# Same-token score term in the HGRN2 mixer: elementwise product plus ones-matmul in place of blockwise query-key matmuls, with the order of score steps, PSUM banks and the `diag` build rearranged

A Trainium2 kernel in raw Bass, reviewed for correctness before it was run.

## The reference

~~~python
import jax, jax.numpy as jnp
from jax import lax
import numpy as np
D_MODEL = 1024
BATCH = 1
SEQ = 256
DEPTH = 1
DEC_BATCH = 1
DEC_SEQ = 1024
PAST_LEN = 256
GRID_W = 64
N_DIR = 2
HG_WIDTH = 512
HG_HEADS = 4
HG_DK = 128
HG_DV = HG_WIDTH // HG_HEADS
HG_CHUNK = 16
LRU_WIDTH = 512
LRU_BLOCKS = 8
LRU_BLOCK = LRU_WIDTH // LRU_BLOCKS
LRU_C = 8.0
CONV_W = 4
CONV_LEFT = 2
D_FF = 4 * D_MODEL
EPS = 1e-6
POS_BASE = 10000.0
HG_QF = N_DIR * HG_HEADS * HG_DK
SPLITS = (HG_QF, 2 * HG_QF, 2 * HG_QF + HG_WIDTH, 2 * HG_QF + 2 * HG_WIDTH,
          2 * HG_QF + 2 * HG_WIDTH + LRU_WIDTH)
IN_COLS = 2 * HG_QF + 2 * HG_WIDTH + 2 * LRU_WIDTH
MIX_WIDTH = HG_WIDTH + LRU_WIDTH
kernel_name = "hybrid_hgrn2_rglru_diffusion_step"
def rms_norm(x, gain):
    xf = x.astype(jnp.float32)
    y = xf * lax.rsqrt(jnp.mean(xf * xf, axis=-1, keepdims=True) + EPS)
    return (y * gain.astype(jnp.float32)).astype(x.dtype)
def grid_pos_embed(n_tok, dtype):
    rows = n_tok // GRID_W
    rr, cc = jnp.meshgrid(jnp.arange(rows), jnp.arange(GRID_W), indexing='ij')
    quarter = D_MODEL // 4
    omega = 1.0 / (POS_BASE ** (jnp.arange(quarter, dtype=jnp.float32) / quarter))
    def emb(pos):
        ang = pos.reshape(-1, 1).astype(jnp.float32) * omega
        return jnp.concatenate([jnp.sin(ang), jnp.cos(ang)], axis=-1)
    return jnp.concatenate([emb(rr), emb(cc)], axis=-1).astype(dtype)
def hgrn2_chunkwise(q, logf, v, s0):
    B, T, H, K = q.shape
    C = HG_CHUNK
    N = T // C
    k = -jnp.expm1(logf)
    qc, kc, vc, lf = [a.reshape(B, N, C, H, -1) for a in (q, k, v, logf)]
    b = jnp.cumsum(lf, axis=2)
    mask = jnp.tril(jnp.ones((C, C), dtype=bool))[None, None, :, :, None, None]
    rel = b[:, :, :, None] - b[:, :, None, :]
    decay = jnp.where(mask, jnp.exp(jnp.minimum(rel, 0.0)), 0.0)
    attn = jnp.einsum('bnthk,bnshk,bntshk->bnhts', qc, kc, decay)
    o_intra = jnp.einsum('bnhts,bnshv->bnthv', attn, vc)
    b_last = b[:, :, -1]
    k_dec = kc * jnp.exp(b_last[:, :, None] - b)
    d_state = jnp.einsum('bnshk,bnshv->bnhkv', k_dec, vc)
    chunk_decay = jnp.exp(b_last)
    def step(s, inp):
        dec, ds = inp
        return dec[..., None] * s + ds, s
    s_fin, s_in = lax.scan(step, s0, (jnp.moveaxis(chunk_decay, 1, 0),
                                      jnp.moveaxis(d_state, 1, 0)))
    s_in = jnp.moveaxis(s_in, 0, 1)
    o_inter = jnp.einsum('bnthk,bnhkv->bnthv', qc * jnp.exp(b), s_in)
    return (o_intra + o_inter).reshape(B, T, H, -1), s_fin
def block_diag(x, w, bias):
    xb = x.reshape(x.shape[0], x.shape[1], LRU_BLOCKS, LRU_BLOCK)
    return jnp.einsum('btnd,nde->btne', xb, w).reshape(x.shape) + bias
def rglru_scan(x, wa, ba, wx, bx, lam, h0):
    r = jax.nn.sigmoid(block_diag(x, wa, ba))
    i = jax.nn.sigmoid(block_diag(x, wx, bx))
    log_a = -LRU_C * r * jax.nn.softplus(-lam)
    a = jnp.exp(log_a)
    u = jnp.sqrt(-jnp.expm1(2.0 * log_a)) * (i * x)
    u = u.at[:, 0].add(a[:, 0] * h0)
    def comb(left, right):
        a1, b1 = left
        a2, b2 = right
        return a1 * a2, a2 * b1 + b2
    _, h = lax.associative_scan(comb, (a, u), axis=1)
    return h, h[:, -1]
def dwconv_centred(x, w, bias):
    T = x.shape[1]
    xp = jnp.pad(x, ((0, 0), (CONV_LEFT, CONV_W - 1 - CONV_LEFT), (0, 0)))
    out = bias
    for j in range(CONV_W):
        out = out + xp[:, j:j + T] * w[j]
    return out
def mixer(h, p, l, hg_s0, lru_s0):
    f32 = jnp.float32
    B, T, _ = h.shape
    proj = h @ p['w_in'][l]
    hq, hf, hi, hgate, lx, lg = jnp.split(proj, SPLITS, axis=-1)
    q = jax.nn.silu(hq.astype(f32)).reshape(B, T, N_DIR, HG_HEADS, HG_DK)
    lb = jnp.cumsum(jax.nn.softmax(p['hg_lb_logits'].astype(f32), axis=0), axis=0)[l]
    fz = hf.astype(f32).reshape(B, T, N_DIR, HG_HEADS, HG_DK)
    logf = jnp.log(lb + (1.0 - lb) * jax.nn.sigmoid(fz))
    v = hi.astype(f32).reshape(B, T, HG_HEADS, HG_DV)
    o_f, s_f = hgrn2_chunkwise(q[:, :, 0], logf[:, :, 0], v, hg_s0[:, 0])
    o_b, s_b = hgrn2_chunkwise(jnp.flip(q[:, :, 1], 1), jnp.flip(logf[:, :, 1], 1),
                               jnp.flip(v, 1), hg_s0[:, 1])
    o = o_f + jnp.flip(o_b, 1)
    o = rms_norm(o, p['hg_norm_gain'][l]) * jax.nn.silu(hgate.astype(f32)).reshape(B, T, HG_HEADS, HG_DV)
    hg_out = o.reshape(B, T, HG_WIDTH)
    xc = dwconv_centred(lx.astype(f32), p['conv_w'][l].astype(f32), p['conv_b'][l].astype(f32))
    h_f, e_f = rglru_scan(xc, p['lru_wa'][l, 0].astype(f32), p['lru_ba'][l, 0].astype(f32),
                          p['lru_wx'][l, 0].astype(f32), p['lru_bx'][l, 0].astype(f32),
                          p['lru_lambda'][l, 0].astype(f32), lru_s0[:, 0])
    h_b, e_b = rglru_scan(jnp.flip(xc, 1), p['lru_wa'][l, 1].astype(f32), p['lru_ba'][l, 1].astype(f32),
                          p['lru_wx'][l, 1].astype(f32), p['lru_bx'][l, 1].astype(f32),
                          p['lru_lambda'][l, 1].astype(f32), lru_s0[:, 1])
    lru_out = (h_f + jnp.flip(h_b, 1)) * jax.nn.gelu(lg.astype(f32))
    mix = jnp.concatenate([hg_out, lru_out], axis=-1).astype(h.dtype) @ p['w_out'][l]
    return mix, jnp.stack([s_f, s_b], axis=1), jnp.stack([e_f, e_b], axis=1)
def run_trunk(x, cond, p, hg_init, lru_init):
    hg_fin, lru_fin = [], []
    for l in range(DEPTH):
        m = (jax.nn.silu(cond.astype(jnp.float32)) @ p['w_ada'][l].astype(jnp.float32)
             + p['b_ada'][l].astype(jnp.float32))[:, None, :].astype(x.dtype)
        sh1, sc1, g1, sh2, sc2, g2 = jnp.split(m, 6, axis=-1)
        h = rms_norm(x, p['norm1_gain'][l]) * (1.0 + sc1) + sh1
        mix, s_hg, s_lru = mixer(h, p, l, hg_init[:, l].astype(jnp.float32),
                                 lru_init[:, l].astype(jnp.float32))
        x = x + g1 * mix
        h = rms_norm(x, p['norm2_gain'][l]) * (1.0 + sc2) + sh2
        ff = jnp.square(jax.nn.relu(h @ p['w_ff1'][l])) @ p['w_ff2'][l]
        x = x + g2 * ff
        hg_fin.append(s_hg)
        lru_fin.append(s_lru)
    y = rms_norm(x, p['final_gain'])
    return y, jnp.stack(hg_fin, axis=1), jnp.stack(lru_fin, axis=1)
def setup_inputs(seed: int = 0) -> dict:
    key = jax.random.key(seed)
    ks = jax.random.split(key, 26)
    def nrm(k, shape, s):
        return jax.random.normal(k, shape, jnp.float32) * s
    a8 = jax.random.uniform(ks[20], (DEPTH, N_DIR, LRU_WIDTH), jnp.float32, minval=0.9, maxval=0.999)
    a = a8 ** (1.0 / LRU_C)
    lam = jnp.log(a) - jnp.log1p(-a)
    return {
        'x_prompt': nrm(ks[0], (BATCH, SEQ, D_MODEL), 1.0),
        'x_sample': nrm(ks[1], (DEC_BATCH, DEC_SEQ, D_MODEL), 1.0),
        'c': nrm(ks[2], (DEC_BATCH, D_MODEL), 1.0),
        'state_hgrn': nrm(ks[3], (DEC_BATCH, DEPTH, N_DIR, HG_HEADS, HG_DK, HG_DV), 0.3),
        'state_rglru': nrm(ks[4], (DEC_BATCH, DEPTH, N_DIR, LRU_WIDTH), 0.5),
        'c_ctx': nrm(ks[5], (D_MODEL,), 1.0),
        'w_ada': nrm(ks[6], (DEPTH, D_MODEL, 6 * D_MODEL), 0.5 * D_MODEL ** -0.5),
        'b_ada': nrm(ks[7], (DEPTH, 6 * D_MODEL), 0.02),
        'norm1_gain': 1.0 + nrm(ks[8], (DEPTH, D_MODEL), 0.02),
        'norm2_gain': 1.0 + nrm(ks[9], (DEPTH, D_MODEL), 0.02),
        'w_in': nrm(ks[10], (DEPTH, D_MODEL, IN_COLS), D_MODEL ** -0.5),
        'hg_lb_logits': nrm(ks[11], (DEPTH + 1, N_DIR, HG_HEADS, HG_DK), 0.5),
        'hg_norm_gain': 1.0 + nrm(ks[12], (DEPTH, HG_HEADS, HG_DV), 0.02),
        'conv_w': nrm(ks[13], (DEPTH, CONV_W, LRU_WIDTH), CONV_W ** -0.5),
        'conv_b': nrm(ks[14], (DEPTH, LRU_WIDTH), 0.02),
        'lru_wa': nrm(ks[15], (DEPTH, N_DIR, LRU_BLOCKS, LRU_BLOCK, LRU_BLOCK), LRU_BLOCK ** -0.5),
        'lru_ba': nrm(ks[16], (DEPTH, N_DIR, LRU_WIDTH), 0.02),
        'lru_wx': nrm(ks[17], (DEPTH, N_DIR, LRU_BLOCKS, LRU_BLOCK, LRU_BLOCK), LRU_BLOCK ** -0.5),
        'lru_bx': nrm(ks[18], (DEPTH, N_DIR, LRU_WIDTH), 0.02),
        'lru_lambda': lam,
        'w_out': nrm(ks[21], (DEPTH, MIX_WIDTH, D_MODEL), MIX_WIDTH ** -0.5),
        'w_ff1': nrm(ks[22], (DEPTH, D_MODEL, D_FF), D_MODEL ** -0.5),
        'w_ff2': nrm(ks[23], (DEPTH, D_FF, D_MODEL), D_FF ** -0.5),
        'final_gain': 1.0 + nrm(ks[24], (D_MODEL,), 0.02),
    }
def reference(x_prompt, x_sample, c, state_hgrn, state_rglru, c_ctx, w_ada, b_ada,
              norm1_gain, norm2_gain, w_in, hg_lb_logits, hg_norm_gain, conv_w, conv_b,
              lru_wa, lru_ba, lru_wx, lru_bx, lru_lambda, w_out, w_ff1, w_ff2, final_gain):
    p = {'w_ada': w_ada, 'b_ada': b_ada, 'norm1_gain': norm1_gain, 'norm2_gain': norm2_gain,
         'w_in': w_in, 'hg_lb_logits': hg_lb_logits, 'hg_norm_gain': hg_norm_gain,
         'conv_w': conv_w, 'conv_b': conv_b, 'lru_wa': lru_wa, 'lru_ba': lru_ba,
         'lru_wx': lru_wx, 'lru_bx': lru_bx, 'lru_lambda': lru_lambda, 'w_out': w_out,
         'w_ff1': w_ff1, 'w_ff2': w_ff2, 'final_gain': final_gain}
    bp = x_prompt.shape[0]
    hg_zero = jnp.zeros((bp, DEPTH, N_DIR, HG_HEADS, HG_DK, HG_DV), jnp.float32)
    lru_zero = jnp.zeros((bp, DEPTH, N_DIR, LRU_WIDTH), jnp.float32)
    y_prompt, hg_ctx, lru_ctx = run_trunk(x_prompt, c_ctx[None, :], p, hg_zero, lru_zero)
    new_state_hgrn = hg_ctx.astype(x_prompt.dtype)
    new_state_rglru = lru_ctx.astype(x_prompt.dtype)
    xs = x_sample + grid_pos_embed(x_sample.shape[1], x_sample.dtype)[None]
    y_sample, _, _ = run_trunk(xs, c, p, state_hgrn, state_rglru)
    return (y_prompt, y_sample, new_state_hgrn, new_state_rglru)
_drawn_inputs = setup_inputs
def setup_inputs(seed=0):
    import zlib
    import numpy as np
    out = dict(_drawn_inputs(seed))
    spreads = {}
    factors = {'state_hgrn': 64.0,
     'state_rglru': 3.594,
     'norm1_gain': 3.32,
     'norm2_gain': 18.345,
     'hg_norm_gain': 23.437,
     'lru_ba': 21.96,
     'lru_bx': 8.0,
     'final_gain': 24.529}
    for name, (base, spread) in spreads.items():
        noise = np.random.default_rng([zlib.crc32(name.encode()), seed]).standard_normal(out[name].shape)
        drawn = base * np.exp(spread * noise) if base else spread * noise
        out[name] = __import__('jax').numpy.asarray(drawn.astype(out[name].dtype))
    for name, factor in factors.items():
        out[name] = (out[name] * factor).astype(out[name].dtype)
    return out
~~~

## The kernel before

This version passed the check below.

Parts that the change does not touch are left out, as marked.

~~~python
import concourse.bass as bass
from concourse import mybir
from contextlib import ExitStack
F32 = mybir.dt.float32
F32R = mybir.dt.float32r
I32 = mybir.dt.int32
ALU = mybir.AluOpType
ACT = mybir.ActivationFunctionType
P = 128
D_MODEL = 1024
CTX, LAT = 256, 1024
TOKENS = CTX + LAT
GRID_W = 64
KT = D_MODEL // P
IN_BLOCKS, FF_BLOCKS, ADA_BLOCKS = 32, 32, 48
HEADS, DIRS = 4, 2
CHUNKS = TOKENS // P
CTX_CHUNKS = CTX // P
EPS = 1e-6
LRU_C = 8.0
CONV_LEFT = 2
TOK_BLOCKS = ((0, 256), (256, 512), (768, 512))
SEGS = ((0, CTX, 0), (CTX, LAT, 1))
GROUPS = ((0, 2), (2, 4), (6, 4))
T_F0, T_F1, T_GATE, T_Q0, T_Q1, T_V, T_LX, T_LG = range(8)
SPILLED = {T_F0: 0, T_F1: 0, T_GATE: 1, T_LG: 1}
PER_HEAD = 8
VEC = {}
# ... lines 29 to 33 left out
NVEC = _at
LEVELS = 7
MASKED = 5
MASKS = 1 + MASKED
POS_COLS = 4 * (LAT // GRID_W) + 4 * GRID_W
KB = 1024
BASE = 16512
AREA = BASE + 3328
# ... lines 42 to 60 left out
REST = 2 * P
def condition_rows(nc, g, bank, tile, k, n):
# ... lines 63 to 65 left out
    return last
def turned_rows(bank, at_col, blocks):
    return bank[:, at_col:at_col + blocks * P].rearrange("p (b j r) -> p j b r", b=blocks, j=4)[:, :, :, 0:2]
def modulation_add(nc, g, bank, at_col, first_block, blocks):
    n = 4 * blocks
    return nc.vector.tensor_tensor(
# ... lines 72 to 76 left out
def modulation_and_input(nc, g, a):
    ctx = ExitStack()
    with ctx:
        sem = lambda n: ctx.enter_context(nc.semaphore(n))
# ... lines 81 to 97 left out
        PAIRS_OF_BANKS = ((0, 1), (2, 3), (6, 7))
        banks = lambda c: [g.bank[b] for b in PAIRS_OF_BANKS[c % 3]]
        EARLY_CHUNKS = 6
        PARTS, SUM_BANKS = ((0, EARLY_CHUNKS), (EARLY_CHUNKS, CHUNKS)), (5, 2)
# ... lines 102 to 160 left out
        def _(pe):
            def turn(c):
# ... lines 163 to 168 left out
                last.then_inc(turned, 1)
            def sums(c):
                pe.wait_ge(added, c + 1)
                part = int(c >= EARLY_CHUNKS)
# ... lines 173 to 217 left out
        def _(dve):
            nc.vector.memset(g.ones[:, :], 1.0).then_inc(g.constants_ready, 1)
            nc.vector.memset(g.eps[:, :], EPS).then_inc(setup, 1)
            nc.vector.memset(rows[:, :], 0.0).then_inc(zeroed, 1)
            nc.vector.memset(g.mod_rows[:, :], 0.0).then_inc(zeroed, 1)
            def move(c):
# ... lines 224 to 231 left out
                for r in range(2):
                    row = 2 * (c - CTX_CHUNKS) + r
                    nc.vector.tensor_tensor(
                        x[:, 0:4, c * P + r * GRID_W:c * P + (r + 1) * GRID_W],
                        low[:, :].rearrange("p (f t) -> p f t", f=4)[:, :, r * GRID_W:(r + 1) * GRID_W],
                        pos_r[:, :, row:row + 1].broadcast_to([P, 4, GRID_W]), ALU.add).then_inc(moved, 1)
                nc.vector.tensor_tensor(
                    x[:, 4:8, at_c].rearrange("p f (r c) -> p f r c", r=2),
                    high[:, :].rearrange("p (f r c) -> p f r c", f=4, r=2),
                    pos_c[:, :, :].unsqueeze(2).broadcast_to([P, 4, 2, GRID_W]), ALU.add).then_inc(moved, 1)
            def invert(part):
                c0, c1 = PARTS[part]
# ... lines 244 to 275 left out
class FirstNorm:
    SHIFT = slice(CTX, CTX + 2)
    CONDITION_AFTER, ROWS_AFTER, TURN_AFTER = 1, 5, 6
    ROW_BANK = 7
# ... lines 280 to 370 left out
def split_weights(nc, act, dve, i, s, ring):
    if act is not None:
# ... lines 373 to 375 left out
        nc.scalar.activation(ring.hi[:, s, :], ring.raw[:, s, :], ACT.Copy).then_inc(ring.hi_ready[s], 1)
    if dve is not None:
        dve.wait_ge(ring.hi_ready[s], i + 1)
        nc.vector.tensor_tensor(ring.lo[:, s, :], ring.raw[:, s, :], ring.hi[:, s, :].bitcast(F32),
                                ALU.subtract).then_inc(ring.lo_ready[s], 1)
class Ring:
    def __init__(self, nc, name, kb, sem=None, raw_slots=2):
        if sem is not None:
            two = lambda n: [sem(f"{name}{n}{s}") for s in range(2)]
            self.raw_in, self.hi_ready, self.lo_ready, self.used = (
                two(n) for n in ("raw_in", "hi_ready", "lo_ready", "used"))
        self.raw = at(nc, name + "raw", [P, raw_slots, D_MODEL], F32, kb)
        kb += 4 * raw_slots
        self.hi = at(nc, name + "hi", [P, 2, D_MODEL], F32R, kb)
        self.lo = at(nc, name + "lo", [P, 2, D_MODEL], F32R, kb + 8)
SLOTS = 3 * PER_HEAD
LEAD = 4
(S_SELF, S_LEVELS, S_HALF32, S_HALF64, S_KEYS, S_ADD, S_ADD2, S_OUT, S_OUT2, S_SUM, S_SPREAD) = (
    0, 1, 6, 7, 8, 9, 10, 11, 12, 13, 14)
S_GATES = 15
S_SMALL = 8
S_TURN = S_LEVELS + 1
EARLY, LATE = (0, 1, 2, 4, 5, 6), (3, 7)
S_EARLY = LEAD
OUT_UNITS = 3 * KT
S_HEAD_SPLIT = S_GATES + 1
S_TILE_SPLIT = S_GATES + 7
S_LATE_WEIGHTS = S_GATES + 3
FIRST_BANKS = (0, 1, 3, 4, 5, 6)
MIX_BANKS = (3, 4, 5, 6, 7)
LATE_BANKS = (4, 5, 6, 7, 2)
STATE_ORDER = ((0, 0), (1, 0), (0, 1), (1, 2), (0, 2), (1, 1))
class Banks:
    def __init__(self, sem):
        uses = [("diag",)]
        for l in range(MASKED):
            if l + S_LEVELS == S_TURN:
                uses += [("vt", n) for n in range(3)]
            uses += [("level", l)]
        uses += [("half32",), ("half64", 0), ("half64", 1)]
        uses += [("kt", d, n) for d, n in STATE_ORDER] + [("ds", d, n) for d, n in STATE_ORDER]
        uses += [("out", n) for n in range(3)] + [("sum", n) for n in range(3)]
        uses += [("lru", d, ax, b) for d in range(DIRS) for ax in range(2) for b in range(3)]
        self.where, self.count = {}, dict.fromkeys(MIX_BANKS, 0)
        for i, name in enumerate(uses):
            b = MIX_BANKS[i % len(MIX_BANKS)]
            self.where[name] = (b, self.count[b])
            self.count[b] += 1
        self.full = {b: sem(f"bank_full{b}") for b in MIX_BANKS}
        self.free = {b: sem(f"bank_free{b}") for b in MIX_BANKS}
    def bank(self, name):
        return self.where[name][0]
# ... lines 428 to 436 left out
    def filled(self, ins, name):
        ins.then_inc(self.full[self.bank(name)], 1)
    def read(self, ins, name):
        ins.then_inc(self.free[self.bank(name)], 1)
def state_steps(d, n):
# ... lines 442 to 459 left out
STATE_STEPS = sum(len(state_steps(d, n)) - 1 for d, n in STATE_ORDER)
CONV_N = 7
SERIES = 8
SMALL_STEPS = 4 + 2 + 5 + (SERIES - 1) + 4
class FeedForward:
    SHIFT = slice(CTX, CTX + 2)
    HALF = LAT // 2
    PAIRS = FF_BLOCKS // 2
    QUARTER = TOKENS // 4
    SUM_BANK, SPREAD_BANKS = 3, (4, 3)
    CTX_BANKS, PLAIN_BANKS = (6, 7), ((0, 1), (2, 5))
    BANK_OF = {1: 3, 6: 4, 5: 0, 7: 1, 2: 2, 3: 5, 4: 6}
    CTX_BANK = 7
    S1, S3, S2, S4 = range(4)
    SLOT_ORDER = (S2, S1, S3, S4)
    UNITS = 3 * KT
    UNIT_BANKS = (3, 4, 7, 0)
    TURN_BANKS = ((1, 2), (5, 6))
    PER = UNITS // 4
    RING = 8
    SIZES = (2,) + (4,) * 7 + (2,)
    LAST_BLOCKS = (1, 2, 0)
# ... lines 482 to 655 left out
    def plain_pair(self, pe, late_added):
# ... lines 657 to 669 left out
        for k in range(KT):
# ... lines 671 to 687 left out
            if k in (3, 6):
                for j in (0, 1) if k == 3 else (2, 3):
# ... lines 690 to 692 left out
                    nc.tensor.matmul(g.bank[self.SPREAD_BANKS[j % 2]][:, 0:self.QUARTER],
                                     g.ident[:, 32 * j:32 * j + 1].broadcast_to([P, P]), self.rstd[:, :],
                                     start=True, stop=True).then_inc(self.spread, 1)
    def product_pair(self, pe, p, q):
        after_plain = first(p - 1)
# ... lines 698 to 711 left out
        if after_plain:
            pe.wait_ge(self.read[11], 1)
        else:
            pe.wait_ge(self.read[22], p)
        self.product(5, q).then_inc(self.full5, 1)
        self.context_product(pe, p, q, 1)
        pe.wait_ge(self.s_ready, summed + 3)
        if after_plain:
            pe.wait_ge(self.t_ready, 3)
            pe.wait_ge(self.read[12], 1)
        else:
            pe.wait_ge(self.u3_made, p - 1)
        self.product(7, q).then_inc(self.full7, 1)
        if after_plain:
            pe.wait_ge(self.read[21], 1)
        else:
            pe.wait_ge(self.read[11], p)
        self.product(2, q).then_inc(self.full2, 1)
        pe.wait_ge(self.s_ready, summed + 4)
        if after_plain:
            pe.wait_ge(self.read[22], 1)
        else:
            pe.wait_ge(self.read[12], p)
        self.product(3, q).then_inc(self.full3, 1)
        if after_plain:
            pe.wait_ge(self.t_ready, 4)
        else:
            pe.wait_ge(self.read[21], p)
        self.product(4, q).then_inc(self.full4, 1)
    def rstd_of(self, n):
# ... lines 742 to 748 left out
    def finish_block(self, dve, n, i, p, other):
        dve.wait_ge({2: self.full2, 3: self.full3, 4: self.full4, 5: self.full5}[i], p)
        self.nc.vector.tensor_tensor(self.c[n][:, :], self.bank(i)[:, :], other[:, :], ALU.add).then_inc(self.read[n], 1)
        dve.wait_ge(self.read[n], p + 1)
        self.nc.vector.tensor_tensor(self.c[n][:, :], self.c[n][:, :], self.rstd_of(n), ALU.mult).then_inc(self.scaled[n], 1)
    def free_block(self, dve, n, p):
# ... lines 755 to 829 left out
    def scalar_pair(self, act, p, q, last=False):
# ... lines 831 to 839 left out
        act.wait_ge(self.full1, p)
        act.wait_ge(self.read[11], p)
        nc.scalar.activation(self.p1[:, :], self.bank(1)[:, :], ACT.Copy).then_inc(self.p1_copied, 1)
        self.context_relu(act, p, q, 0)
# ... lines 844 to 899 left out
    def load_x(self, sp, i):
        sp.dma_start(self.x[:, i, :], self.g.x_scratch[:, i * TOKENS:(i + 1) * TOKENS]).then_inc(self.x_back[i], 16)
    def load_hidden(self, sp, f, slot):
        sp.dma_start(self.hid[slot][0][:, :], self.g.hidden[ds(f), :, :].rearrange("a p n -> p (a n)")
# ... lines 904 to 929 left out
    FIRST_TILES, LAST_TILES = ((0, 0, 0), (1, 1, 0)), ((30, 6, 3), (31, 7, 3))
# ... lines 931 to 958 left out
    def sync(self, sp):
# ... lines 960 to 968 left out
        def group(g, tiles, following):
# ... lines 970 to 977 left out
            if first(g):
                sp.dma_start(self.gain[:, :], a["final_gain"].broadcast_to([P, D_MODEL])).then_inc(self.gain_in, 16)
        self.over_groups(sp, group)
        for i, c in enumerate(self.y_order()):
# ... lines 982 to 986 left out
    def scalar(self, act):
# ... lines 988 to 1026 left out
        for n in (11, 12, 21, 22):
            act.wait_ge(self.read[n], 1)
            self.relu_after(act, n, 0, 0)
        self.over_pairs(act, lambda p, q, end=False: self.scalar_pair(act, p, q, end))
# ... lines 1031 to 1040 left out
        for i in range(CHUNKS):
            act.wait_ge(self.turned, i + 1)
            for half in range(2):
                if i:
                    act.wait_ge(self.y_squared, 2 * i + half - 1)
                nc.scalar.activation(self.squares[:, half, :], self.y_banks(i)[half][:, :], ACT.Square,
                                     accum_out=self.sums[:, i, half:half + 1]).then_inc(self.y_squared, 1)
            act.wait_ge(self.totalled, i + 1)
            nc.scalar.activation(self.y_root[:, i:i + 1], self.total[:, i:i + 1], ACT.Sqrt, bias=g.eps[:, 0:1],
                                 scale=1.0 / D_MODEL).then_inc(self.y_rooted, 1)
    def tensor(self, pe, late_added):
# ... lines 1052 to 1056 left out
        pe.wait_ge(self.ctx_read, 2 * self.PAIRS)
        pe.wait_ge(self.read[22], self.PAIRS)
        def group(n, tiles, following, last=False, between=lambda u: None):
            for u in range(self.UNITS):
                m, b = self.place(u, last)
# ... lines 1062 to 1090 left out
        for n in (11, 12, 21):
            pe.wait_ge(self.read[n], self.PAIRS)
        group(len(self.SIZES) - 1, self.LAST_TILES, (), True, turns)
    def vector(self, dve):
# ... lines 1095 to 1134 left out
        for i, (n, b) in enumerate(zip((11, 12, 21, 22), sum(self.PLAIN_BANKS, ()))):
            dve.wait_ge(self.plain_full, i + 1)
            nc.vector.tensor_tensor(self.c[n][:, :], g.bank[b][:, :], self.rstd_of(n), ALU.mult).then_inc(self.read[n], 1)
        for i in (1, 2, 3):
            self.sum_lo(dve, 1, i)
# ... lines 1140 to 1220 left out
def projections_and_mixers(nc, g, a):
    ctx = ExitStack()
    with ctx:
        ctx.enter_context(nc.cleanup_on_exit())
        sem = lambda n: nc.alloc_semaphore("mx_" + n)
# ... lines 1226 to 1232 left out
        ada_raw = buf("ada_raw", [P, 2, D_MODEL], 114)
        at_row = lambda i: 122 + 5 * i
        qfk = buf("qfk", [P, 6, TOKENS], at_row(0))
        ROW_Q1, ROW_F0, ROW_Q0, ROW_F1, ROW_K0, ROW_K1 = range(6)
        q = [qfk[:, ROW_Q0, :], qfk[:, ROW_Q1, :]]
        f = [qfk[:, ROW_F0, :], qfk[:, ROW_F1, :]]
        k = [qfk[:, ROW_K0, :], qfk[:, ROW_K1, :]]
        def in_rows(row, column, *dims):
            return bass.AP(qfk, row * TOKENS + column, [[6 * TOKENS, P]] + [list(d) for d in dims])
        k_mixed = buf("k_mixed", row, at_row(9))
        v = buf("v", row, at_row(6))
        scores = buf("scores", [P, CHUNKS, P], at_row(6))
        gate = buf("gate", row, at_row(7))
        v_tok = buf("v_tok", [P, CHUNKS, P], at_row(8))
        k_tok = [buf("k_tok0", [P, CHUNKS, P], at_row(9)), buf("k_tok1", [P, CHUNKS, P], at_row(10))]
        state = [buf("state0", [P, CHUNKS, P], at_row(11)), buf("state1", [P, CHUNKS, P], at_row(12))]
        lx, lg = buf("lx", row, at_row(13)), buf("lg", row, at_row(14))
        o_sq, o_gain = buf("o_sq", row, at_row(1)), buf("o_gain", row, at_row(3))
        xc = buf("xc", row, at_row(4))
        r = [buf("r0", row, at_row(5)), buf("r1", row, at_row(9))]
        ig = [buf("ig0", row, at_row(8)), buf("ig1", row, at_row(10))]
        dec, sq = buf("dec", row, at_row(11)), buf("sq", row, at_row(12))
        tiles = {T_LX: lx, T_LG: lg, T_V: v, T_GATE: gate, T_Q0: q[0], T_F0: f[0], T_Q1: q[1], T_F1: f[1]}
        diag = buf("diag", [P, CHUNKS, 32], 197)
        head_vecs = buf("head_vecs", [P, 9], 198.25)
        new_lru = buf("new_lru", [P, 8], 198.3125)
        root = buf("root", row, at_row(1))
        last_state = [buf("last0", [P, P], 198.5), buf("last1", [P, P], 199)]
        lru_w = buf("lru_w", [P, 4, P], 199.5)
        masks = buf("masks", [P, MASKS, 32], 201.5)
        small = buf("small", [P, 16, 8], 203)
        bias, bias_ready = buf("bias", [P, 2, 2], 203.5), sem("bias_ready")
# ... lines 1265 to 1271 left out
        out_slot = lambda m: 2 - m % 2 if m else 0
        late_raw, late_w_lo = buf("late_raw", [P, KT, 2, P], at_row(0)), buf("late_w_lo", [P, KT, 2, P], at_row(0), F32R)
        late_w_hi = buf("late_w_hi", [P, KT, 2, P], at_row(0) + 8, F32R)
        late_hi = [buf("late_hi0", row, at_row(6), F32R), buf("late_hi1", row, at_row(4), F32R)]
        late_lo = [buf("late_lo0", row, at_row(7), F32R), buf("late_lo1", row, at_row(14), F32R)]
        tile_hi = buf("tile_hi", row, at_row(8), F32R)
        lb, one_lb, neg_lb = (small[:, i, :] for i in range(3))
        ada_in, conditioned, rows_ready, rows_turned, mod_done = (
            two("ada_in"), sem("conditioned"), sem("rows_ready"), sem("rows_turned"), sem("mod_done"))
        amp_ready = sem("amp_ready")
        stored = two("stored")
        unit_full, staged = two("unit_full"), two("staged")
        bk = Banks(sem)
        tile_in = {t: sem(f"tile_in{t}") for t in SPILLED}
        const_in, states_in, lru_w_in = sem("const_in"), sem("states_in"), sem("lru_w_in")
        zeroed, states_zero, small_act, small_dve = sem("zeroed"), sem("states_zero"), sem("small_act"), sem("small_dve")
        sig_ready, q_ready, gate_ready = sem("sig_ready"), sem("q_ready"), sem("gate_ready")
        kf_ready, qk_ready, tot_ready, placed = sem("kf_ready"), sem("qk_ready"), sem("tot_ready"), sem("placed")
        mixed_ready = sem("mixed_ready")
        state_step, squared, rstd_ready, vecs_ready = (
            sem("state_step"), sem("squared"), sem("rstd_ready"), sem("vecs_ready"))
        head_done, head_stored, tile_done, tile_stored, last_stored, lru_stored = (
            sem("head_done"), sem("head_stored"), sem("tile_done"), sem("tile_stored"), sem("last_stored"),
            sem("lru_stored"))
        conv, lru_exp, ix_ready, gap_ready, gap_root, u_ready, scanned, lg_ready = (
            sem("conv"), sem("lru_exp"), sem("ix_ready"), sem("gap_ready"), sem("gap_root"), sem("u_ready"),
            sem("scanned"), sem("lg_ready"))
        early_in = [sem(f"early_in{b}") for b in range(3)]
        x_in = two("x_in")
        out_in = [sem(f"out_in{i}") for i in range(3)]
        out_hi_ready, out_lo_ready = sem("out_hi_ready"), sem("out_lo_ready")
# ... lines 1303 to 1306 left out
        QK_N = 2 + LEVELS * DIRS
        def spills(h, t):
            return (h * 2 + SPILLED[t]) * 16
        def wait_evicted(eng, h, t):
            eng.wait_ge(staged[t % 2], (h * (PER_HEAD // 2) + t // 2) * 3 + 3)
        def qk_count(level):
            return 2 + DIRS * level
        def turns(eng, project, mix, out):
# ... lines 1315 to 1332 left out
        def _(sp):
# ... lines 1334 to 1348 left out
            def load_x(m):
                sp.dma_start(g.x[:, m, :], g.x_scratch[:, m * TOKENS:(m + 1) * TOKENS]).then_inc(x_in[m % 2], 16)
            def load_out(m):
                i = out_slot(m)
# ... lines 1353 to 1460 left out
            load_modulation(0, 0)
            sp.dma_start(masks[:, :, :], a["masks"]).then_inc(const_in, 16)
            load_weights(0, 2)
            sp.dma_start(g.x_scratch, g.x_first[:, :, :].rearrange("p k t -> p (k t)")).then_inc(spilled, 16)
# ... lines 1465 to 1472 left out
        def _(act):
# ... lines 1474 to 1485 left out
            def project(h, u, last):
# ... lines 1487 to 1526 left out
                if u == 14:
                    if first(h):
                        act.wait_ge(small_dve, SMALL_STEPS)
                    for d in range(DIRS):
                        act.wait_ge(tile_in[(T_F0, T_F1)[d]], h * 16 + 16)
                        nc.scalar.activation(f[d][:, :], f[d][:, :], ACT.Sigmoid).then_inc(sig_ready, 1)
# ... lines 1533 to 1535 left out
                if u == 18:
                    act.wait_ge(tile_in[T_GATE], h * 16 + 16)
                    nc.scalar.activation(gate[:, :], gate[:, :], ACT.Silu).then_inc(gate_ready, 1)
                    for d in range(DIRS):
                        wait_evicted(act, h, (T_Q0, T_Q1)[d])
                        nc.scalar.activation(q[d][:, :], q[d][:, :], ACT.Silu).then_inc(q_ready, 1)
            def mix_keys(h, level):
                size = 2 ** level
                half = [(2 * size, TOKENS // (2 * size)), (1, size)]
                nc.scalar.activation(bass.AP(k_mixed, 0, [[TOKENS, P], [size, 2]] + [list(d) for d in half]),
                                     in_rows(ROW_K0, 0, ((ROW_K1 - ROW_K0) * TOKENS + size, 2), *half), ACT.Copy
                                     ).then_inc(mixed_ready, 1)
            def mix(h, step):
                if step == S_SELF:
                    act.wait_ge(kf_ready, h * 4 + 4)
                    if not first(h):
                        act.wait_ge(scanned, h * 7)
                    mix_keys(h, 0)
                if step == S_TURN:
                    if not first(h):
                        act.wait_ge(tile_stored, h * 32)
                    for n, (c0, kc) in enumerate(GROUPS):
                        to_sbuf(h, ("vt", n), flat(v_tok, c0, kc), kc * P)
                if S_LEVELS <= step < S_LEVELS + MASKED - 1:
                    level = step - S_LEVELS
                    act.wait_ge(qk_ready, h * QK_N + qk_count(level) + 1)
                    mix_keys(h, level + 1)
                if step == S_HALF32:
                    bk.wait_full(act, h, ("half32",))
                    for j in range(4):
# ... lines 1566 to 1570 left out
                if step == S_HALF64:
                    for part in range(2):
# ... lines 1573 to 1579 left out
                        bk.read(ins, ("half64", part))
                    bk.wait_read(act, h, ("level", MASKED - 1))
                    for j in range(4):
                        rows = slice(32 * j, 32 * j + 32)
                        ins = nc.scalar.activation(scores[rows, :, rows], diag[rows, :, :], ACT.Copy)
                    ins.then_inc(placed, 1)
                if step == S_KEYS:
                    for d, n in STATE_ORDER:
# ... lines 1588 to 1659 left out
        def _(pe):
            def blocks(tensor, c, size, j):
                return tensor[:, c * P + size * j:c * P + size * j + size]
            def project(h, u, last):
# ... lines 1664 to 1697 left out
            def transpose(h, name, src, c0, kc):
# ... lines 1699 to 1702 left out
                bk.filled(ins, name)
            def level_scores(h, level):
                name, size = ("level", level), 2 ** level
                bk.wait_free(pe, h, name)
                pe.wait_ge(mixed_ready, h * MASKED + level + 1)
                pe.wait_ge(qk_ready, h * QK_N + qk_count(level))
                for c in range(CHUNKS):
                    for j in range(4):
                        queries = in_rows(ROW_Q1, c * P + 32 * j, (2 * size, 16 // size),
                                          ((ROW_Q0 - ROW_Q1) * TOKENS + size, 2), (1, size))
                        ins = nc.tensor.matmul(g.bank[bk.bank(name)][32 * j:32 * j + 32, c * 32:(c + 1) * 32],
                                               blocks(k_mixed, c, 32, j), queries, start=True, stop=True)
                bk.filled(ins, name)
            def mix(h, step):
                if step == S_TURN:
                    wait_evicted(pe, h, T_V)
                    for n, (c0, kc) in enumerate(GROUPS):
                        transpose(h, ("vt", n), v, c0, kc)
                if step == S_SELF:
                    bk.wait_free(pe, h, ("diag",))
                    pe.wait_ge(q_ready, h * 2 + 2)
                    pe.wait_ge(kf_ready, h * 4 + 4)
                    for c in range(CHUNKS):
                        for j in range(4):
                            for d in range(DIRS):
                                ins = nc.tensor.matmul(
                                    g.bank[bk.bank(("diag",))][32 * j:32 * j + 32, c * 32:(c + 1) * 32],
                                    blocks(k[d], c, 32, j), blocks(q[d], c, 32, j), start=(d == 0), stop=(d == 1))
                    bk.filled(ins, ("diag",))
                if S_LEVELS <= step < S_LEVELS + MASKED:
                    level_scores(h, step - S_LEVELS)
                if step == S_HALF32:
                    bk.wait_free(pe, h, ("half32",))
                    pe.wait_ge(qk_ready, h * QK_N + qk_count(MASKED))
                    for c in range(CHUNKS):
                        for j in range(4):
                            d = j % 2
                            ins = nc.tensor.matmul(g.bank[bk.bank(("half32",))][32 * j:32 * j + 32, c * 32:(c + 1) * 32],
                                                   blocks(k[d], c, 32, j), blocks(q[d], c, 32, j ^ 1),
                                                   start=True, stop=True)
                    bk.filled(ins, ("half32",))
                if step == S_HALF64:
                    pe.wait_ge(qk_ready, h * QK_N + qk_count(MASKED + 1))
                    for part in range(2):
                        name = ("half64", part)
                        bk.wait_free(pe, h, name)
                        for c in range(5):
                            for d in range(DIRS):
                                ins = nc.tensor.matmul(g.bank[bk.bank(name)][64 * d:64 * d + 64, c * 64:(c + 1) * 64],
                                                       blocks(k[d], 5 * part + c, 64, d),
                                                       blocks(q[d], 5 * part + c, 64, 1 - d), start=True, stop=True)
                        bk.filled(ins, name)
                if step == S_KEYS:
                    pe.wait_ge(qk_ready, h * QK_N + QK_N)
                    for d, n in STATE_ORDER:
                        transpose(h, ("kt", d, n), k[d], *GROUPS[n])
# ... lines 1759 to 1768 left out
                if step in (S_OUT, S_OUT2):
                    pe.wait_ge(placed, h + 1)
                    pe.wait_ge(states_in, h * 32 + 32)
                    for n in ((0,), (1, 2))[step - S_OUT]:
# ... lines 1773 to 1827 left out
        def _(dve):
            def project(h, u, last):
# ... lines 1830 to 1840 left out
                if u in (15, 18):
# ... lines 1842 to 1846 left out
                    for d in ((0,), (1,))[u // 18]:
                        at_h = ds(h + 4 * d)
                        dve.wait_ge(sig_ready, h * 2 + d + 1)
                        nc.vector.tensor_scalar(k[d][:, :], f[d][:, :], neg_lb[:, at_h], one_lb[:, at_h],
                                                ALU.mult, ALU.add).then_inc(kf_ready, 1)
                        nc.vector.tensor_scalar(f[d][:, :], f[d][:, :], one_lb[:, at_h], lb[:, at_h],
                                                ALU.mult, ALU.add).then_inc(kf_ready, 1)
            def modulation_columns(h):
                dve.wait_ge(rows_turned, h + 1)
                modulation_add(nc, g, g.bank[2], REST, 16 + h * PER_HEAD, 2).then_inc(mod_done, 1)
            def one_level(h, level):
                size = 2 ** level
                pairs = TOKENS // (2 * size)
                for name in ([("level", level)], [("half32",)], [("half64", 0), ("half64", 1)])[max(0, level - MASKED + 1)]:
                    bk.wait_full(dve, h, name)
                if level:
                    dve.wait_ge(tot_ready, h * LEVELS + level)
                half = [(2 * size, pairs), (1, size)]
                keys = in_rows(ROW_K0, 0, ((ROW_K1 - ROW_K0) * TOKENS + size, 2), *half)
                queries = in_rows(ROW_Q1, 0, ((ROW_Q0 - ROW_Q1) * TOKENS + size, 2), *half)
                spread = [(2 * size, pairs), (0, size)]
                key_totals = in_rows(ROW_F0, size, ((ROW_F1 - ROW_F0) * TOKENS - size, 2), *spread)
                query_totals = in_rows(ROW_F1, size, ((ROW_F0 - ROW_F1) * TOKENS - size, 2), *spread)
                nc.vector.tensor_tensor(keys, keys, key_totals, ALU.mult).then_inc(qk_ready, 1)
                nc.vector.tensor_tensor(queries, queries, query_totals, ALU.mult).then_inc(qk_ready, 1)
                dve.wait_ge(qk_ready, h * QK_N + qk_count(level + 1))
                both = lambda column: in_rows(ROW_F0, column, ((ROW_F1 - ROW_F0) * TOKENS, DIRS), (2 * size, pairs))
                nc.vector.tensor_tensor(both(0), both(0), both(size), ALU.mult).then_inc(tot_ready, 1)
                if level < MASKED:
                    name, mask = ("level", level), 1 + level
                    bk.wait_read(dve, h, ("level", level - 1) if level else ("diag",))
                    bk.read(nc.vector.copy_predicated(
                        diag[:, :, :], masks[:, mask:mask + 1, :].bitcast(I32).broadcast_to([P, CHUNKS, 32]),
                        g.bank[bk.bank(name)][:, 0:CHUNKS * 32].rearrange("p (c t) -> p c t", t=32)), name)
            def states(h, order):
                for d, n in order:
                    name = ("ds", d, n)
                    bk.wait_full(dve, h, name)
                    if n:
                        before = [m for e, m in STATE_ORDER if e == d]
                        bk.wait_read(dve, h, ("ds", d, before[before.index(n) - 1]))
                    todo = state_steps(d, n)
                    for i, (c, into) in enumerate(todo):
                        if i:
                            dve.wait_ge(state_step, h * STATE_STEPS + state_at[d, n] + i)
                        c_in = c - GROUPS[n][0]
                        ins = nc.vector.scalar_tensor_tensor(
                            last_state[d][:, :] if into is None else state[d][:, into, :], state[d][:, c, :],
                            f[d][:, c * P:c * P + 1], g.bank[bk.bank(name)][:, c_in * P:(c_in + 1) * P],
                            ALU.mult, ALU.add)
                        if i == len(todo) - 1:
                            bk.read(ins, name)
                        else:
                            ins.then_inc(state_step, 1)
# ... lines 1901 to 1917 left out
                                                       ).then_inc(conv, 1)
            def scan(h, d):
                dve.wait_ge(gap_root, h * 2 + d + 1)
                dve.wait_ge(ix_ready, h * 2 + d + 1)
                nc.vector.tensor_tensor(ig[d][:, :], ig[d][:, :], sq[:, :], ALU.mult).then_inc(u_ready, 1)
                dve.wait_ge(u_ready, h * 2 + d + 1)
                for t0, tn, c in SEGS:
                    view = lambda t: t[:, t0:t0 + tn] if d == 0 else t[:, t0:t0 + tn][:, ::-1]
                    nc.vector.tensor_tensor_scan(view(r[d]), view(dec), view(ig[d]),
                                                 g.v("h0", h + 4 * d) if c else 0.0, ALU.mult, ALU.add
                                                 ).then_inc(scanned, 1)
            def mix(h, step):
                if step == S_SELF:
                    bk.wait_full(dve, h, ("diag",))
                    for d in range(DIRS):
                        dve.wait_ge(kf_ready, h * 4 + 2 * d + 2)
                        nc.vector.tensor_tensor(q[d][:, :], q[d][:, :], f[d][:, :], ALU.mult).then_inc(qk_ready, 1)
                    bk.read(nc.vector.tensor_tensor(
                        diag[:, :, :], g.bank[bk.bank(("diag",))][:, 0:CHUNKS * 32].rearrange("p (c t) -> p c t", t=32),
                        masks[:, 0:1, :].broadcast_to([P, CHUNKS, 32]), ALU.mult), ("diag",))
                    if not first(h):
                        dve.wait_ge(scanned, h * 7)
                    nc.vector.memset(state[0][:, 0, :], 0.0).then_inc(states_zero, 1)
                    nc.vector.memset(state[1][:, CTX_CHUNKS - 1, :], 0.0).then_inc(states_zero, 1)
                if S_LEVELS <= step < S_LEVELS + LEVELS:
                    one_level(h, step - S_LEVELS)
                if step == S_KEYS:
                    nc.vector.tensor_copy(head_vecs[:, 0:4], g.vecs[:, VEC["ba"]:VEC["ba"] + 16].rearrange(
                        "p (n t) -> p n t", t=HEADS)[:, :, ds(h)].rearrange("p n a -> p (n a)")).then_inc(vecs_ready, 1)
                    nc.vector.tensor_copy(head_vecs[:, 4:5], g.v("hg_gain", h)).then_inc(vecs_ready, 1)
                    nc.vector.tensor_copy(head_vecs[:, 5:9], small[:, 3:5, :].rearrange(
                        "p n (d t) -> p (n d) t", t=HEADS)[:, :, ds(h)].rearrange("p n a -> p (n a)")
                                          ).then_inc(vecs_ready, 1)
                if step == S_ADD:
                    dve.wait_ge(states_in, h * 32 + 32)
                    dve.wait_ge(tot_ready, h * LEVELS + LEVELS)
                    states(h, STATE_ORDER[:4])
                if step == S_ADD2:
                    states(h, STATE_ORDER[4:])
                if step == S_OUT:
                    wait_evicted(dve, h, T_LX)
                    convolve(h, (CONV_LEFT, 0, 1))
                if step == S_OUT2:
                    convolve(h, (3,))
                if step == S_SPREAD:
                    dve.wait_ge(gate_ready, h + 1)
                    for n, (t0, tn) in enumerate(TOK_BLOCKS):
# ... lines 1965 to 2048 left out
def rest_of_projection_and_feed_forward(nc, g, a, late):
    ctx = ExitStack()
    with ctx:
        sem = lambda n: ctx.enter_context(nc.semaphore("ff_" + n))
# ... lines 2053 to 2100 left out
def backbone_step(nc, a):
# ... lines 2102 to 2126 left out
    g.proj = nc.dram_tensor("proj", [IN_BLOCKS, P, TOKENS], F32, kind="Internal").ap()
    g.mix_hi = nc.dram_tensor("mix_hi", [len(EARLY), P, TOKENS], F32, kind="Internal").ap()
    g.mix_lo = nc.dram_tensor("mix_lo", [len(EARLY), P, TOKENS], F32, kind="Internal").ap()
    g.hidden = nc.dram_tensor("hidden", [FF_BLOCKS, P, TOKENS], F32, kind="Internal").ap()
    g.x_scratch = nc.dram_tensor("x_scratch", [P, KT * TOKENS], F32, kind="Internal").ap()
# ... lines 2132 to 2136 left out
    with ctx:
        g.constants_ready = ctx.enter_context(nc.semaphore("constants_ready"))
        g.bank = [ctx.enter_context(nc.psum_tensor(f"bank{b}", [P, 512], F32)) for b in range(8)]
        sem = lambda n: ctx.enter_context(nc.semaphore(n))
# ... lines 2141 to 2161 left out
def kernel(**inputs):
# ... lines 2163 to 2188 left out
    a = {n[3:]: nc.dram_tensor(n, x.shape, mybir.dt.from_np(x.dtype), kind="ExternalInput").ap()
         for n, x in arrays.items()}
    outs = {"y_prompt": (CTX, D_MODEL), "y_sample": (LAT, D_MODEL), "new_hgrn": (DIRS, HEADS, P, P), "new_lru": (P, 8)}
    for n, shape in outs.items():
        a[n] = nc.dram_tensor("out_" + n, shape, F32, kind="ExternalOutput").ap()
# ... lines 2194 to 2198 left out
~~~

## The change

Only the diagonal of the 32x32 blocks is needed from the undecayed query-key product, so 80 small matmuls per head do work that is mostly masked away. The change multiplies q and k elementwise on VectorE for both directions and adds the two. Four matmuls against a block of ones then give every token's sum on the 32 rows of its block. The diagonal is merged into `diag` by a predicated copy after level 0, so the queries can be scaled at once and level 0 starts earlier.

~~~diff
--- before.py
+++ after.py
@@ -389,10 +389,11 @@
         self.hi = at(nc, name + "hi", [P, 2, D_MODEL], F32R, kb)
         self.lo = at(nc, name + "lo", [P, 2, D_MODEL], F32R, kb + 8)
 SLOTS = 3 * PER_HEAD
 LEAD = 4
-(S_SELF, S_LEVELS, S_HALF32, S_HALF64, S_KEYS, S_ADD, S_ADD2, S_OUT, S_OUT2, S_SUM, S_SPREAD) = (
+(S_QUERIES, S_LEVELS, S_HALF32, S_HALF64, S_KEYS, S_ADD, S_ADD2, S_OUT, S_OUT2, S_SUM, S_SPREAD) = (
     0, 1, 6, 7, 8, 9, 10, 11, 12, 13, 14)
+S_SELF = S_LEVELS
 S_GATES = 15
 S_SMALL = 8
 S_TURN = S_LEVELS + 1
 EARLY, LATE = (0, 1, 2, 4, 5, 6), (3, 7)
@@ -406,13 +407,15 @@
 LATE_BANKS = (4, 5, 6, 7, 2)
 STATE_ORDER = ((0, 0), (1, 0), (0, 1), (1, 2), (0, 2), (1, 1))
 class Banks:
     def __init__(self, sem):
-        uses = [("diag",)]
+        uses = []
         for l in range(MASKED):
             if l + S_LEVELS == S_TURN:
                 uses += [("vt", n) for n in range(3)]
             uses += [("level", l)]
+            if l + S_LEVELS == S_SELF:
+                uses += [("diag",)]
         uses += [("half32",), ("half64", 0), ("half64", 1)]
         uses += [("kt", d, n) for d, n in STATE_ORDER] + [("ds", d, n) for d, n in STATE_ORDER]
         uses += [("out", n) for n in range(3)] + [("sum", n) for n in range(3)]
         uses += [("lru", d, ax, b) for d in range(DIRS) for ax in range(2) for b in range(3)]
@@ -1248,8 +1251,9 @@
         state = [buf("state0", [P, CHUNKS, P], at_row(11)), buf("state1", [P, CHUNKS, P], at_row(12))]
         lx, lg = buf("lx", row, at_row(13)), buf("lg", row, at_row(14))
         o_sq, o_gain = buf("o_sq", row, at_row(1)), buf("o_gain", row, at_row(3))
         xc = buf("xc", row, at_row(4))
+        prod = buf("prod", [P, DIRS, TOKENS], at_row(10))
         r = [buf("r0", row, at_row(5)), buf("r1", row, at_row(9))]
         ig = [buf("ig0", row, at_row(8)), buf("ig1", row, at_row(10))]
         dec, sq = buf("dec", row, at_row(11)), buf("sq", row, at_row(12))
         tiles = {T_LX: lx, T_LG: lg, T_V: v, T_GATE: gate, T_Q0: q[0], T_F0: f[0], T_Q1: q[1], T_F1: f[1]}
@@ -1286,9 +1290,9 @@
         const_in, states_in, lru_w_in = sem("const_in"), sem("states_in"), sem("lru_w_in")
         zeroed, states_zero, small_act, small_dve = sem("zeroed"), sem("states_zero"), sem("small_act"), sem("small_dve")
         sig_ready, q_ready, gate_ready = sem("sig_ready"), sem("q_ready"), sem("gate_ready")
         kf_ready, qk_ready, tot_ready, placed = sem("kf_ready"), sem("qk_ready"), sem("tot_ready"), sem("placed")
-        mixed_ready = sem("mixed_ready")
+        multiplied, mixed_ready = sem("multiplied"), sem("mixed_ready")
         state_step, squared, rstd_ready, vecs_ready = (
             sem("state_step"), sem("squared"), sem("rstd_ready"), sem("vecs_ready"))
         head_done, head_stored, tile_done, tile_stored, last_stored, lru_stored = (
             sem("head_done"), sem("head_stored"), sem("tile_done"), sem("tile_stored"), sem("last_stored"),
@@ -1545,9 +1549,9 @@
                 nc.scalar.activation(bass.AP(k_mixed, 0, [[TOKENS, P], [size, 2]] + [list(d) for d in half]),
                                      in_rows(ROW_K0, 0, ((ROW_K1 - ROW_K0) * TOKENS + size, 2), *half), ACT.Copy
                                      ).then_inc(mixed_ready, 1)
             def mix(h, step):
-                if step == S_SELF:
+                if step == S_QUERIES:
                     act.wait_ge(kf_ready, h * 4 + 4)
                     if not first(h):
                         act.wait_ge(scanned, h * 7)
                     mix_keys(h, 0)
@@ -1717,21 +1721,18 @@
                 if step == S_TURN:
                     wait_evicted(pe, h, T_V)
                     for n, (c0, kc) in enumerate(GROUPS):
                         transpose(h, ("vt", n), v, c0, kc)
+                if S_LEVELS <= step < S_LEVELS + MASKED:
+                    level_scores(h, step - S_LEVELS)
                 if step == S_SELF:
                     bk.wait_free(pe, h, ("diag",))
-                    pe.wait_ge(q_ready, h * 2 + 2)
-                    pe.wait_ge(kf_ready, h * 4 + 4)
-                    for c in range(CHUNKS):
-                        for j in range(4):
-                            for d in range(DIRS):
-                                ins = nc.tensor.matmul(
-                                    g.bank[bk.bank(("diag",))][32 * j:32 * j + 32, c * 32:(c + 1) * 32],
-                                    blocks(k[d], c, 32, j), blocks(q[d], c, 32, j), start=(d == 0), stop=(d == 1))
+                    pe.wait_ge(multiplied, h * 2 + 2)
+                    sums = prod[:, 0, :].rearrange("p (c j t) -> p j c t", j=4, t=32)
+                    for j in range(4):
+                        ins = nc.tensor.matmul(g.bank[bk.bank(("diag",))][32 * j:32 * j + 32, 0:CHUNKS * 32],
+                                               g.ones[:, 0:32], sums[:, j, :, :], start=True, stop=True)
                     bk.filled(ins, ("diag",))
-                if S_LEVELS <= step < S_LEVELS + MASKED:
-                    level_scores(h, step - S_LEVELS)
                 if step == S_HALF32:
                     bk.wait_free(pe, h, ("half32",))
                     pe.wait_ge(qk_ready, h * QK_N + qk_count(MASKED))
                     for c in range(CHUNKS):
@@ -1872,13 +1873,19 @@
                 dve.wait_ge(qk_ready, h * QK_N + qk_count(level + 1))
                 both = lambda column: in_rows(ROW_F0, column, ((ROW_F1 - ROW_F0) * TOKENS, DIRS), (2 * size, pairs))
                 nc.vector.tensor_tensor(both(0), both(0), both(size), ALU.mult).then_inc(tot_ready, 1)
                 if level < MASKED:
-                    name, mask = ("level", level), 1 + level
-                    bk.wait_read(dve, h, ("level", level - 1) if level else ("diag",))
-                    bk.read(nc.vector.copy_predicated(
-                        diag[:, :, :], masks[:, mask:mask + 1, :].bitcast(I32).broadcast_to([P, CHUNKS, 32]),
-                        g.bank[bk.bank(name)][:, 0:CHUNKS * 32].rearrange("p (c t) -> p c t", t=32)), name)
+                    keep_scores(h, ("level", level), 1 + level,
+                                None if level == 0 else ("diag",) if level == 1 else ("level", level - 1))
+            def keep_scores(h, name, mask, kept_before):
+                bk.wait_full(dve, h, name)
+                if kept_before is not None:
+                    bk.wait_read(dve, h, kept_before)
+                elif not first(h):
+                    dve.wait_ge(placed, h)
+                bk.read(nc.vector.copy_predicated(
+                    diag[:, :, :], masks[:, mask:mask + 1, :].bitcast(I32).broadcast_to([P, CHUNKS, 32]),
+                    g.bank[bk.bank(name)][:, 0:CHUNKS * 32].rearrange("p (c t) -> p c t", t=32)), name)
             def states(h, order):
                 for d, n in order:
                     name = ("ds", d, n)
                     bk.wait_full(dve, h, name)
@@ -1926,22 +1933,27 @@
                     nc.vector.tensor_tensor_scan(view(r[d]), view(dec), view(ig[d]),
                                                  g.v("h0", h + 4 * d) if c else 0.0, ALU.mult, ALU.add
                                                  ).then_inc(scanned, 1)
             def mix(h, step):
-                if step == S_SELF:
-                    bk.wait_full(dve, h, ("diag",))
-                    for d in range(DIRS):
-                        dve.wait_ge(kf_ready, h * 4 + 2 * d + 2)
-                        nc.vector.tensor_tensor(q[d][:, :], q[d][:, :], f[d][:, :], ALU.mult).then_inc(qk_ready, 1)
-                    bk.read(nc.vector.tensor_tensor(
-                        diag[:, :, :], g.bank[bk.bank(("diag",))][:, 0:CHUNKS * 32].rearrange("p (c t) -> p c t", t=32),
-                        masks[:, 0:1, :].broadcast_to([P, CHUNKS, 32]), ALU.mult), ("diag",))
+                if step == S_QUERIES:
                     if not first(h):
                         dve.wait_ge(scanned, h * 7)
+                    dve.wait_ge(q_ready, h * 2 + 2)
+                    dve.wait_ge(kf_ready, h * 4 + 4)
+                    nc.vector.tensor_tensor(
+                        prod[:, :, :], in_rows(ROW_Q0, 0, ((ROW_Q1 - ROW_Q0) * TOKENS, DIRS), (1, TOKENS)),
+                        in_rows(ROW_K0, 0, ((ROW_K1 - ROW_K0) * TOKENS, DIRS), (1, TOKENS)), ALU.mult).then_inc(multiplied, 1)
+                    for d in range(DIRS):
+                        nc.vector.tensor_tensor(q[d][:, :], q[d][:, :], f[d][:, :], ALU.mult).then_inc(qk_ready, 1)
+                    dve.wait_ge(multiplied, h * 2 + 1)
+                    nc.vector.tensor_tensor(prod[:, 0, :], prod[:, 0, :], prod[:, 1, :], ALU.add).then_inc(multiplied, 1)
+                    dve.wait_ge(multiplied, h * 2 + 2)
                     nc.vector.memset(state[0][:, 0, :], 0.0).then_inc(states_zero, 1)
                     nc.vector.memset(state[1][:, CTX_CHUNKS - 1, :], 0.0).then_inc(states_zero, 1)
                 if S_LEVELS <= step < S_LEVELS + LEVELS:
                     one_level(h, step - S_LEVELS)
+                if step == S_SELF:
+                    keep_scores(h, ("diag",), 0, ("level", 0))
                 if step == S_KEYS:
                     nc.vector.tensor_copy(head_vecs[:, 0:4], g.vecs[:, VEC["ba"]:VEC["ba"] + 16].rearrange(
                         "p (n t) -> p n t", t=HEADS)[:, :, ds(h)].rearrange("p n a -> p (n a)")).then_inc(vecs_ready, 1)
                     nc.vector.tensor_copy(head_vecs[:, 4:5], g.v("hg_gain", h)).then_inc(vecs_ready, 1)
~~~

## The check

The check is the build for the chip, then a run in the instruction-level simulator with its race detector on. The run must end, and the outputs must be finite and agree with the reference within bounds. The ways it can end:

A. it passes
B. a data race: two accesses to the same memory (SBUF, PSUM or DRAM) that nothing orders, a PSUM bank conflict among them
C. a semaphore race: a wait that different increments can meet, or an increment or clear that is not ordered with a wait and can change what the wait sees
D. deadlock or hang: instructions wait on each other for ever, whether the build finds the cycle, the simulator stops, or the run times out
E. NaN or inf turns up in an output or on the way
F. wrong values: finite, but they differ from the reference by more than the check allows
G. a read of memory that was never written or still holds another tile's data, or an access out of bounds
H. the build refuses the kernel: no space, an operand or instruction that the hardware rules do not allow, or a check of the builder such as low-precision accumulation
I. the chip stops the program with an error

## The review, before the run

**Scratch `prod`, rows 10 and 11 (most at risk).** It lies over `k_tok[1]`/`ig[1]` (row 10) and `state[0]`/`dec` (row 11).
- Previous head: DVE waits `scanned, h * 7` before writing. The last scans of `ig[1]` and `dec` raise that count. The PE reads of `k_tok[1]` and `state[0]` come before the writes of `ig[1]` and `dec`.
- RAW: the add waits `multiplied, h * 2 + 1`. PE waits `h * 2 + 2`. Two increments per head match both.
- The memset of `state[0][:, 0, :]` falls inside `prod[:, 1, :]`, and it follows `dve.wait_ge(multiplied, h * 2 + 2)`.
- PE reads only row 10. ACT next writes that row as `k_tok[1]`, after a `kt` bank that PE fills later in its own order.
- The initial-state DMA (`states_in`) also lands in row 11, and its code is not shown. If it waits on `states_zero`, it follows the memsets and so follows `prod`. If it waits only on `scanned`, it races. No visible DVE or PE code waits on `states_zero`, not even beside the `states_in` waits, so the loader is its likely consumer. This place deserves the least trust.

**In-place scaling of q.** `q[d] *= f[d]` follows the product that reads q, with no wait between. This is a same-engine WAR. The passing code has the same pattern: `k[d]` is computed from `f[d]` and then `f[d]` is overwritten. PE no longer reads raw q, so dropping the wait on the `diag` bank is sound. ACT's raw-key read for level 0 still precedes the key update, through `mixed_ready`, PE and the level 0 bank.

**Banks.** The use order is now level0, diag, vt0-2, level1 and so on. PE issues level 0 then diag at step 1, and vt then level 1 at step 2, so the orders match. Level 0 takes bank 3 and diag bank 4; every later name keeps its bank and the totals stay the same. Each use still has one fill and one read. In the first head both writes come after at least the waits they had before.

**`diag` tile.** The writes run level 0, diag, level 1 to 4, each waiting for the read count of the one before. Against ACT's read in the previous head there is `placed, h`, one increment per head. The six masks together cover all 32x32 positions, and ACT waits for level 4, so everything it reads has been written. In the first head the first predicated copy leaves the other positions unwritten. That is harmless unless the simulator judges the whole destination finite.

**Counts.** `qk_ready` still gets 2 + 14 = 16 per head. Level 0 on PE needs 2, raised in DVE step 0. ACT's next key mix needs 3, raised after level 0 is full.

**Deadlock.** DVE step 0 needs ACT's `q_ready` and its own earlier counts, and nothing from PE's mix of this head. PE step 1 needs ACT and DVE step 0. There is no cycle.

**Indices.** Q0 is row 2 and Q1 row 0, so the row step is -2 * TOKENS; negative steps already occur in `query_totals`. K steps +1 row. `sums[:, j]` is 10 x 32 = 320 columns, within one bank of 512 fp32. Bank cell [32j+s, 32c+t] receives token 128c+32j+t, which the mask keeps at s = t. The four outputs fill all 128 partitions, each quadrant with its own `start=True`. The PSUM page of the Trainium skill makes the clear local to a bank and quadrant, so they do not disturb one another. The flat output against a multi-dimensional moving operand is already used in `level_scores`.

**Assumptions on hidden lines.** `g.ones` must have at least 32 fp32 columns; the sums that `SPREAD_BANKS` spreads from rows 32j suggest it does. `masks[0]` must be an identity, as its old use as a multiplier implies.

**Numerics.** The product is fp32, the sum runs over fp32 ones, and the decay at s = t is 1, as in the reference.

A 0.73, B 0.09, C 0.01, D 0.03, E 0.05, F 0.03, G 0.03, H 0.02, I 0.01
Forecast: A.

## The result

The version failed with a data race.

~~~text
RaceCondition: Single-core race (core 0)
WRITE(mx_qfk_491) without proper synchronization with prior op READ(mx_qfk_491) which is DVE instruction #126, but this WRITE is only synchronized with DVE instructions through #125.
Prior Instruction I-6827 : DVE TensorTensor wait:S[mx_kf_ready]>=4 out=[dt.float32@mx_prod_506_set:[[2560, 128], [1, 2560]]] in=[dt.float32@mx_qfk_491_set+2560:[[7680, 128], [-2560, 2], [1, 1280]], dt.float32@mx_qfk_491_set+5120:[[7680, 128], [1, 2560]]] op=AluOpType.mult  update:S[mx_multiplied]++1
Current Instruction I-6828 : DVE TensorTensor out=[dt.float32@mx_qfk_491_set+2560:[[7680, 128], [1, 1280]]] in=[dt.float32@mx_qfk_491_set+2560:[[7680, 128], [1, 1280]], dt.float32@mx_qfk_491_set+1280:[[7680, 128], [1, 1280]]] op=AluOpType.mult  update:S[mx_qk_ready]++1
~~~

## The repair

A later version passed the same check. Against the failing version:

~~~diff
--- before.py
+++ after.py
@@ -1936,21 +1936,21 @@
             def mix(h, step):
                 if step == S_QUERIES:
                     if not first(h):
                         dve.wait_ge(scanned, h * 7)
                     dve.wait_ge(q_ready, h * 2 + 2)
                     dve.wait_ge(kf_ready, h * 4 + 4)
                     nc.vector.tensor_tensor(
                         prod[:, :, :], in_rows(ROW_Q0, 0, ((ROW_Q1 - ROW_Q0) * TOKENS, DIRS), (1, TOKENS)),
                         in_rows(ROW_K0, 0, ((ROW_K1 - ROW_K0) * TOKENS, DIRS), (1, TOKENS)), ALU.mult).then_inc(multiplied, 1)
+                    dve.wait_ge(multiplied, h * 2 + 1)
                     for d in range(DIRS):
                         nc.vector.tensor_tensor(q[d][:, :], q[d][:, :], f[d][:, :], ALU.mult).then_inc(qk_ready, 1)
-                    dve.wait_ge(multiplied, h * 2 + 1)
                     nc.vector.tensor_tensor(prod[:, 0, :], prod[:, 0, :], prod[:, 1, :], ALU.add).then_inc(multiplied, 1)
                     dve.wait_ge(multiplied, h * 2 + 2)
                     nc.vector.memset(state[0][:, 0, :], 0.0).then_inc(states_zero, 1)
                     nc.vector.memset(state[1][:, CTX_CHUNKS - 1, :], 0.0).then_inc(states_zero, 1)
                 if S_LEVELS <= step < S_LEVELS + LEVELS:
                     one_level(h, step - S_LEVELS)
                 if step == S_SELF:
                     keep_scores(h, ("diag",), 0, ("level", 0))
                 if step == S_KEYS:
~~~

## Why

**The fault.** In step `S_QUERIES` VectorE issues two kinds of instruction back to back:

- the product into `prod[:, :, :]`, which reads `q` of both directions and ends in `.then_inc(multiplied, 1)`;
- the loop `nc.vector.tensor_tensor(q[d][:, :], q[d][:, :], f[d][:, :], ALU.mult)`, which overwrites the same `q`.

Nothing between them waits for the product. The first wait on its count, `dve.wait_ge(multiplied, h * 2 + 1)`, stands after the loop. It orders the add, which reads `prod`, but comes too late for the scaling. Each write to `q[d]` therefore has nothing but program order against the product's read of it: a write after read on one engine.

**The message, number by number.** One row is 1280 columns.

- The prior instruction reads `mx_qfk` at +2560 with an outer step of -2560. That is row 2, `ROW_Q0`, then row 0, `ROW_Q1`. Its second input at +5120 is rows 4 and 5, the keys.
- Its wait `S[mx_kf_ready]>=4` is `h * 4 + 4` with h = 0, so this is the first head.
- The current instruction writes +2560 and reads +2560 and +1280. That is `q[0] *= f[0]`, the d = 0 trip of the loop. It carries no wait.
- The product is DVE instruction #126, and the write is ordered only through #125. VectorE raises `kf_ready` itself, so the wait on it orders the write after earlier DVE work, but not after the product.

The d = 1 trip writes row 0, which the product also reads, and has no wait either. The tool stopped at the first pair.

**The old code.** There the raw `q` was read by the PE matmuls of `diag`. VectorE scaled `q` only after `bk.wait_full(dve, h, ("diag",))`. The change moved that read to VectorE and dropped the wait, but put no new one in its place.

**The repair.** It moves one line: `dve.wait_ge(multiplied, h * 2 + 1)` now stands before the loop. Per head `multiplied` rises by two, the product's increment first, so this value means that the product has finished. VectorE runs its stream in order, so the one wait covers both trips. It also still precedes the add, whose read of `prod` stays ordered. This is a real ordering of the reported pair, not a way round the checker, and it covers the d = 1 trip too. The rest of the change (banks, `diag` order, scratch overlap, ones-matmul) is the same in the version that passed.

**Not settled.** In the version that passed, `k[d]` is computed from `f[d]`, and `f[d]` is then overwritten with no wait printed between. The checker accepts that pair. There, one read of a row is followed by an update of that row with the same access pattern. Here a two-row read is followed by a one-row write. Whether that difference is the checker's criterion is not shown. Nor is it shown whether the failing version's values would have been right: the run ended at the race.

## On a chip

Harm on a chip is not shown. The VectorE page of the Trainium skill reports a same-engine read after write seen stale without a semaphore, but measures no write after read; it draws the next op as starting after the last input is consumed, yet adds that an op which is not held starts earlier. So the pair may come out right on silicon, but nothing shown proves it.

## The review in hindsight

The review found the exact pair and cleared it: "This is a same-engine WAR. The passing code has the same pattern: `k[d]` is computed from `f[d]` and then `f[d]` is overwritten." It took one accepted pair as licence for this one. It did not compare the access patterns: that pair covers the same single row, while the product reads two rows through one pattern.

Two printed places point the other way. In `one_level`, `dve.wait_ge(qk_ready, h * QK_N + qk_count(level + 1))` has VectorE wait for its own key and query updates. Those read column 0 of each block of `f`, which the next instruction overwrites, so the wait guards just such a hazard. In the change itself, the memset of `state[0]` waits `multiplied, h * 2 + 2` because the add reads `prod[:, 1, :]`, which lies under it. The review quoted that wait but did not set it against the scaling of `q`, which had none.

The least trust went to the `states_in` load. With that left alone, the repaired version passed.

## What to carry to other kernels

When a read moves from one engine to another, list every later write to the same bytes and find the wait that orders each one; the wait on the old reader's result may no longer do it. Program order on VectorE did not satisfy this race detector for this write after a read, so put the reader's own semaphore before the overwrite. An unguarded pair that once passed does not license another: compare the access patterns, and look also for places in the same kernel that do guard the same kind of pair. A wait for the right value still fails if it stands after the instruction that needs it.
